# A change to a kernel

A Trainium2 kernel in raw Bass for eight cores. Each change is traced through the code before it is run; then its result is given, and at the end why.

## The reference

~~~python
import jax, jax.numpy as jnp
from jax import lax
import numpy as np
D_MODEL = 1024
BATCH = 8
SEQ = 2048
DEPTH = 1
DEC_BATCH = 16
DEC_SEQ = 64
PAST_LEN = 1024
CHUNK = 64
N_HEADS = 16
HEAD_DIM = 64
ATTN_DIM = N_HEADS * HEAD_DIM
CONV_DIM = 1024
CONV_WIDTH = 3
D_FF = 2816
Q_BLOCK = 128
N_MOD = 9
EPS = 1e-6
OFF_Q = 0
OFF_K = OFF_Q + ATTN_DIM
OFF_V = OFF_K + ATTN_DIM
OFF_F = OFF_V + ATTN_DIM
OFF_B = OFF_F + N_HEADS
OFF_C = OFF_B + CONV_DIM
OFF_X = OFF_C + CONV_DIM
OFF_GA = OFF_X + CONV_DIM
OFF_GC = OFF_GA + ATTN_DIM
IN_COLS = OFF_GC + CONV_DIM
MIX_DIM = ATTN_DIM
kernel_name = "fox_shortconv_macaron_adaln_stream"
def rmsnorm(x, g):
    xf = x.astype(jnp.float32)
    y = xf * lax.rsqrt(jnp.mean(xf * xf, axis=-1, keepdims=True) + EPS)
    return (y * g.astype(jnp.float32)).astype(x.dtype)
def modulate(h, shift, scale):
    return h * (1 + scale[:, None, :]) + shift[:, None, :]
def swiglu(h, w_in, w_out):
    a, b = jnp.split(h @ w_in, 2, axis=-1)
    return (jax.nn.silu(a) * b) @ w_out
def fox_attention(q, k, v, logf, past_k, past_v, past_logf):
    B, H, T, _ = q.shape
    P = past_k.shape[2]
    k_all = jnp.concatenate([past_k.astype(k.dtype), k], axis=2)
    v_all = jnp.concatenate([past_v.astype(v.dtype), v], axis=2)
    F = jnp.cumsum(jnp.concatenate([past_logf.astype(jnp.float32), logf], axis=-1), axis=-1)
    k_pos = jnp.arange(P + T)
    q_pos = P + jnp.arange(T)
    Fq = F[..., P:]
    scale = HEAD_DIM ** -0.5
    def attend(args):
        qb, Fqb, qpb = args
        s = jnp.einsum('bhqd,bhkd->bhqk', qb, k_all, preferred_element_type=jnp.float32) * scale
        s = s + (Fqb[..., :, None] - F[..., None, :])
        s = jnp.where(k_pos[None, :] <= qpb[:, None], s, -jnp.inf)
        p = jax.nn.softmax(s, axis=-1)
        return jnp.einsum('bhqk,bhkd->bhqd', p.astype(v_all.dtype), v_all)
    if T <= Q_BLOCK:
        return attend((q, Fq, q_pos))
    nb = T // Q_BLOCK
    qb = q.reshape(B, H, nb, Q_BLOCK, HEAD_DIM).transpose(2, 0, 1, 3, 4)
    Fqb = Fq.reshape(B, H, nb, Q_BLOCK).transpose(2, 0, 1, 3)
    qpb = q_pos.reshape(nb, Q_BLOCK)
    o = lax.map(attend, (qb, Fqb, qpb))
    return o.transpose(1, 2, 0, 3, 4).reshape(B, H, T, HEAD_DIM)
def short_conv(u, past_u, w):
    T = u.shape[1]
    up = jnp.concatenate([past_u.astype(u.dtype), u], axis=1)
    y = w[0] * up[:, 0:T]
    for j in range(1, CONV_WIDTH):
        y = y + w[j] * up[:, j:j + T]
    return y, up[:, -(CONV_WIDTH - 1):]
def encoder_layer(x, c, past_k, past_v, past_logf, past_u,
                  w_ada, b_ada, g_ffn1, w_ffn1_in, w_ffn1_out, g_mix, w_in, b_f,
                  conv_w, w_out, g_ffn2, w_ffn2_in, w_ffn2_out):
    B, T, _ = x.shape
    mod = jax.nn.silu(c) @ w_ada + b_ada
    sh1, sc1, gt1, sh2, sc2, gt2, sh3, sc3, gt3 = jnp.split(mod, N_MOD, axis=-1)
    h = modulate(rmsnorm(x, g_ffn1), sh1, sc1)
    x = x + 0.5 * gt1[:, None, :] * swiglu(h, w_ffn1_in, w_ffn1_out)
    h = modulate(rmsnorm(x, g_mix), sh2, sc2)
    z = h @ w_in
    def heads(a):
        return a.reshape(B, T, N_HEADS, HEAD_DIM).transpose(0, 2, 1, 3)
    q = heads(z[..., OFF_Q:OFF_K])
    k = heads(z[..., OFF_K:OFF_V])
    v = heads(z[..., OFF_V:OFF_F])
    logf = jax.nn.log_sigmoid((z[..., OFF_F:OFF_B] + b_f).astype(jnp.float32)).transpose(0, 2, 1)
    o_attn = fox_attention(q, k, v, logf, past_k, past_v, past_logf)
    o_attn = o_attn.transpose(0, 2, 1, 3).reshape(B, T, ATTN_DIM)
    u = z[..., OFF_C:OFF_X] * z[..., OFF_X:OFF_GA]
    conv_y, new_u = short_conv(u, past_u, conv_w)
    o_conv = z[..., OFF_B:OFF_C] * conv_y
    m = (jax.nn.sigmoid(z[..., OFF_GA:OFF_GC]) * o_attn
         + jax.nn.sigmoid(z[..., OFF_GC:IN_COLS]) * o_conv)
    x = x + gt2[:, None, :] * (m @ w_out)
    h = modulate(rmsnorm(x, g_ffn2), sh3, sc3)
    x = x + 0.5 * gt3[:, None, :] * swiglu(h, w_ffn2_in, w_ffn2_out)
    return x, k, v, logf, new_u
def setup_inputs(seed: int = 0) -> dict:
    key = jax.random.key(seed)
    ks = jax.random.split(key, 24)
    f32 = jnp.float32
    nrm = lambda k, s, sc: jax.random.normal(k, s, f32) * sc
    gain = lambda k, s: 1.0 + 0.05 * jax.random.normal(k, s, f32)
    return {
        "x_prompt": nrm(ks[0], (BATCH, SEQ, D_MODEL), 1.0),
        "x_sample": nrm(ks[1], (DEC_BATCH, DEC_SEQ, D_MODEL), 1.0),
        "cache_k": nrm(ks[2], (DEPTH, DEC_BATCH, N_HEADS, PAST_LEN, HEAD_DIM), 1.0),
        "cache_v": nrm(ks[3], (DEPTH, DEC_BATCH, N_HEADS, PAST_LEN, HEAD_DIM), 1.0),
        "cache_logf": jax.nn.log_sigmoid(2.5 + jax.random.normal(ks[4], (DEPTH, DEC_BATCH, N_HEADS, PAST_LEN), f32)),
        "state_conv": nrm(ks[5], (DEPTH, DEC_BATCH, CONV_WIDTH - 1, CONV_DIM), 1.0),
        "c_prompt": nrm(ks[6], (BATCH, D_MODEL), 1.0),
        "c_sample": nrm(ks[7], (DEC_BATCH, D_MODEL), 1.0),
        "w_ada": nrm(ks[8], (DEPTH, D_MODEL, N_MOD * D_MODEL), D_MODEL ** -0.5),
        "b_ada": nrm(ks[9], (DEPTH, N_MOD * D_MODEL), 0.02),
        "g_ffn1": gain(ks[10], (DEPTH, D_MODEL)),
        "w_ffn1_in": nrm(ks[11], (DEPTH, D_MODEL, 2 * D_FF), D_MODEL ** -0.5),
        "w_ffn1_out": nrm(ks[12], (DEPTH, D_FF, D_MODEL), D_FF ** -0.5),
        "g_mix": gain(ks[13], (DEPTH, D_MODEL)),
        "w_in": nrm(ks[14], (DEPTH, D_MODEL, IN_COLS), D_MODEL ** -0.5),
        "b_f": jax.random.uniform(ks[15], (DEPTH, N_HEADS), f32, 1.0, 4.0),
        "conv_w": nrm(ks[16], (DEPTH, CONV_WIDTH, CONV_DIM), CONV_WIDTH ** -0.5),
        "w_out": nrm(ks[17], (DEPTH, MIX_DIM, D_MODEL), MIX_DIM ** -0.5),
        "g_ffn2": gain(ks[18], (DEPTH, D_MODEL)),
        "w_ffn2_in": nrm(ks[19], (DEPTH, D_MODEL, 2 * D_FF), D_MODEL ** -0.5),
        "w_ffn2_out": nrm(ks[20], (DEPTH, D_FF, D_MODEL), D_FF ** -0.5),
        "g_final": gain(ks[21], (D_MODEL,)),
    }
def reference(x_prompt, x_sample, cache_k, cache_v, cache_logf, state_conv, c_prompt, c_sample,
              w_ada, b_ada, g_ffn1, w_ffn1_in, w_ffn1_out, g_mix, w_in, b_f, conv_w, w_out,
              g_ffn2, w_ffn2_in, w_ffn2_out, g_final):
    Bp = x_prompt.shape[0]
    empty_kv = jnp.zeros((Bp, N_HEADS, 0, HEAD_DIM), x_prompt.dtype)
    empty_f = jnp.zeros((Bp, N_HEADS, 0), jnp.float32)
    zero_u = jnp.zeros((Bp, CONV_WIDTH - 1, CONV_DIM), x_prompt.dtype)
    xp, xs = x_prompt, x_sample
    kp, vp, fp, up, ksm, vsm, fsm, usm = [], [], [], [], [], [], [], []
    for l in range(DEPTH):
        w = (w_ada[l], b_ada[l], g_ffn1[l], w_ffn1_in[l], w_ffn1_out[l], g_mix[l], w_in[l], b_f[l],
             conv_w[l], w_out[l], g_ffn2[l], w_ffn2_in[l], w_ffn2_out[l])
        xp, k_, v_, f_, u_ = encoder_layer(xp, c_prompt, empty_kv, empty_kv, empty_f, zero_u, *w)
        kp.append(k_); vp.append(v_); fp.append(f_); up.append(u_)
        xs, k_, v_, f_, u_ = encoder_layer(xs, c_sample, cache_k[l], cache_v[l], cache_logf[l],
                                           state_conv[l], *w)
        ksm.append(k_); vsm.append(v_); fsm.append(f_); usm.append(u_)
    y_prompt = rmsnorm(xp, g_final)
    y_sample = rmsnorm(xs, g_final)
    return (y_prompt, y_sample,
            jnp.stack(kp), jnp.stack(vp), jnp.stack(fp), jnp.stack(up),
            jnp.stack(ksm), jnp.stack(vsm), jnp.stack(fsm), jnp.stack(usm))
~~~

## The kernel

This version passes the check below. Parts that the changes do not touch are left out, as marked.

~~~python
import struct
import numpy as np
import concourse.bass as bass
import concourse.mybir as mybir
from concourse.bass_utils import run_bass_kernel_spmd
from contextlib import ExitStack
F32 = mybir.dt.float32
BF16 = mybir.dt.bfloat16
AF = mybir.ActivationFunctionType
ALU = mybir.AluOpType
NCORES = 8
D = 1024
NT = 2176
NPR = 2048
# ... lines 15 to 29 left out
MASKVAL = -30000.0
# ... lines 31 to 52 left out
class Prog:
# ... lines 54 to 69 left out
    def _collect(self, eng_sem, reads, writes, waits, is_pe):
        need = {}
        def add(tok):
# ... lines 73 to 79 left out
        for b in reads:
            add(b.w)
        for b in writes:
            add(b.w)
            for s, v in b.r.items():
                add((s, v))
        for t in waits:
            add(t)
        return need
    def _update(self, tok, reads, writes):
        s, v = tok
        for b in reads:
# ... lines 92 to 96 left out
    def _push(self, eng, fn, need, sem, tok):
        rec = (eng, fn, need, sem, tok)
        self.ops[eng].append(rec)
        self.order.append(rec)
    def op(self, eng, fn, reads=(), writes=(), waits=()):
        ex = [b for b in reads if b.excl]
        if ex:
            writes = list(writes) + [b for b in ex if b not in writes]
        s = self.esem[eng]
        if eng == "gpsimd" and s.count > 0:
            waits = list(waits) + [(s, s.count)]
        need = self._collect(s, reads, writes, waits, eng == "tensor")
        s.count += 1
        tok = (s, s.count)
        self._update(tok, reads, writes)
        self._push(eng, fn, need, s, tok)
        return tok
    def dma(self, eng, fn, reads=(), writes=(), waits=(), sem=None):
        if sem is None:
            lst = self.dsems.setdefault(eng, [])
            if len(lst) < 12:
                lst.append(Sem(self, "d_%s%d" % (eng, len(lst)), 16))
# ... lines 119 to 121 left out
        need = self._collect(None, reads, writes, waits, False)
# ... lines 123 to 127 left out
        self._update(tok, reads, writes)
# ... lines 129 to 138 left out
    def prune(self):
# ... lines 140 to 142 left out
        for eng, fn, need, sem, tok in self.order:
            st = state[eng]
            left = [(s, v) for s, v in need.items() if st.get(s, 0) < v]
            keep = []
            for s, v in left:
# ... lines 148 to 158 left out
                if not implied:
                    keep.append((s, v))
            for s, v in left:
                if st.get(s, 0) < v:
                    st[s] = v
                for s3, v3 in know.get((s, v), {}).items():
# ... lines 165 to 170 left out
            out[eng].append((fn, keep, sem))
# ... lines 172 to 188 left out
class Ring:
# ... lines 190 to 196 left out
    def add(self, key, slot, src, n):
        self.plan.append((key, slot, src, n))
# ... lines 199 to 209 left out
    def done(self, key):
        self.released.add(key)
        self.pump()
def build_program():
# ... lines 214 to 244 left out
    with ExitStack() as ctx:
        P = Prog(nc, ctx)
        RX = P.sb("RX", [128, XTOT], F32)
        H = P.sb("H", [128, 8, NT], BF16)
        RG = P.sb("RG", [128, 11 * NT], BF16)
# ... lines 250 to 257 left out
        ident_bf = P.sb("ident_bf", [128, 128], BF16)
        maskneg = P.sb("maskneg", [128, 128], BF16)
# ... lines 260 to 274 left out
        PB = [P.ps("pb%d" % i, [128, 512]) for i in range(8)]
        PBB = [Buf("pb%d" % i, excl=True) for i in range(8)]
# ... lines 277 to 305 left out
        PT = [RG[:, 8 * NT + i * 512:8 * NT + (i + 1) * 512] for i in range(4)]
# ... lines 307 to 318 left out
        XB = [[Buf("x%d_%d" % (k, t)) for t in range(5)] for k in range(8)]
# ... lines 320 to 323 left out
        B_const = Buf("const")
# ... lines 325 to 331 left out
        def alias_seed(bufs, srcs):
            toks = {}
            for sbuf in srcs:
# ... lines 335 to 337 left out
                for s_, v_ in sbuf.r.items():
                    toks[s_] = max(toks.get(s_, 0), v_)
            for b_ in bufs:
                for s_, v_ in toks.items():
# ... lines 342 to 352 left out
        def plan_j(name, w, j, slot):
            ring.add((name, j), slot, rows(w, j), 2048)
        def plan_ada(kind, slots):
            for q in range(4):
                ring.add(("ada", kind, q), slots[q], rows(w_ada, kind * 4 + q), 2048)
        def plan_wo(name, w, half, slots):
            for q in range(6):
                j0 = half * 11 + 2 * q
                nj = 2 if q < 5 else 1
                ring.add((name, half, q), slots[q],
# ... lines 363 to 387 left out
        for c in range(8):
            for g in range(4):
                ring.add(("in", c, g), aslots[(4 * c + g) % 6], rows(w_in, 4 * c + g), 2048)
        for q in range(4):
            ring.add(("wout", q), [3, 6, 4, 5][q],
# ... lines 393 to 401 left out
        def mm(items, reads, writes, skip=False):
            def fn(e, items=items):
                ins = None
                for (o, l, r, st, sp) in items:
# ... lines 406 to 410 left out
            return P.op("tensor", fn, reads=reads, writes=writes)
        def act(out, in_, func, reads, writes, bias=None, scale=None):
# ... lines 413 to 417 left out
            return P.op("scalar", lambda e: e.activation(out=out, in_=in_, func=func, **kw),
                        reads=reads, writes=writes)
        def vec(fn, reads, writes):
            return P.op("vector", fn, reads=reads, writes=writes)
# ... lines 422 to 449 left out
        P.op("gpsimd", lambda e: e.memset(ones_bf[:], 1.0), writes=[B_const])
        P.op("gpsimd", lambda e: e.memset(zer_bf[:], 0.0), writes=[B_const])
        P.op("gpsimd", lambda e: e.affine_select(out=ident_bf[:], in_=zer_bf[:], pattern=[[-1, 128]],
                                                  compare_op=ALU.not_equal, fill=1.0, base=0,
                                                  channel_multiplier=1), reads=[B_const], writes=[B_const])
        P.op("gpsimd", lambda e: e.affine_select(out=maskneg[:], in_=zer_bf[:], pattern=[[1, 128]],
                                                  compare_op=ALU.is_ge, fill=MASKVAL, base=0,
                                                  channel_multiplier=-1), reads=[B_const], writes=[B_const])
        for hh in range(2):
            P.op("gpsimd", lambda e, hh=hh: e.tensor_copy(out=mask2[:, hh * 64:(hh + 1) * 64], in_=maskneg[:, 0:64]),
                 reads=[B_const], writes=[B_const])
            P.op("gpsimd", lambda e, hh=hh: e.affine_select(
                out=mask2[:, 128 + hh * 64:192 + hh * 64], in_=zer_bf[:, 0:64], pattern=[[1, 64]],
                compare_op=ALU.is_ge, fill=MASKVAL, base=64, channel_multiplier=-1),
                reads=[B_const], writes=[B_const])
            P.op("gpsimd", lambda e, hh=hh: e.affine_select(
                out=mask2[:, 128 + hh * 64:192 + hh * 64], in_=mask2[:, 128 + hh * 64:192 + hh * 64],
                pattern=[[0, 64]], compare_op=ALU.is_ge, fill=MASKVAL, base=-64, channel_multiplier=1),
                reads=[B_const], writes=[B_const])
# ... lines 469 to 478 left out
        def split_rows(Nb, n, R, HM, bN, bR, bH):
            def pool(fn, reads, writes):
                return P.op("gpsimd", fn, reads=reads, writes=writes)
# ... lines 482 to 487 left out
        def cached_sum(s, hf):
            t0 = hf * 512
            P.dma("sync", lambda e: e.dma_start(out=cA[hf], in_=lfc[s, :, t0:t0 + 512]), writes=[B_cA[hf]])
            def body():
# ... lines 492 to 499 left out
                P.dma("sync", lambda e: e.dma_start(
                    out=fcd[:, :, s, t0:t0 + 512].rearrange("r h t -> h r t"), in_=cH), reads=[B_cH], writes=[b_])
                B_fcd.append(b_)
# ... lines 503 to 510 left out
        def ada_kind(kind):
            bank = stat_bank()
            for q in range(4):
# ... lines 514 to 518 left out
                items = []
                for j2 in range(2):
                    jj = 2 * q + j2
                    items += [(PB[bank][:, jj * 3:jj * 3 + 3], v[:, j2, k, :], CSB[:, k * 3:k * 3 + 3],
                               k == 0, k == 7) for k in range(8)]
                mm(items, [sb_, B_csb], [PBB[bank]])
# ... lines 525 to 527 left out
            vec(lambda e: e.tensor_tensor(out=MOD[:, sl24], in0=PB[bank][:, 0:24], in1=BADA[:, sl24], op=ALU.add),
                [PBB[bank], B_bada], [B_mod[kind]])
            if kind in (1, 4, 7):
                a = {1: 0, 4: 1, 7: 2}[kind]
                vec(lambda e: e.scalar_tensor_tensor(
                    out=DER[:, a * 24:(a + 1) * 24], in0=MOD[:, sl24], scalar=1.0,
                    in1=G3[:, a * 24:(a + 1) * 24], op0=ALU.add, op1=ALU.mult),
# ... lines 535 to 549 left out
        def n_stats(tb):
            n = TBS[tb][1]
            bank = nbank[tb] = stat_bank()
            mm([(PB[bank][:, 0:n], ones_bf[:], SQB[k][:, 0:n], k == 0, k == 7) for k in range(8)],
               B_sq + [B_const], [PBB[bank]])
            act(LNT[:, 0:n], PB[bank][:, 0:n], AF.Ln, [PBB[bank]], [B_lnt], bias=EPS, scale=1.0 / D)
            act(PB[bank][:, 0:n], LNT[:, 0:n], AF.Exp, [B_lnt], [PBB[bank]], scale=-0.5)
        def n_mod(tb, k, a_idx, sh_kind):
# ... lines 558 to 562 left out
            for (lo, ln_, seq_) in segs(tb):
                vec(lambda e, lo=lo, ln_=ln_, seq_=seq_: e.scalar_tensor_tensor(
                    out=TW[i][:, lo:lo + ln_], in0=x_[:, lo:lo + ln_], scalar=der_ap(a_idx, k, seq_),
                    in1=PB[bank][:, lo:lo + ln_], op0=ALU.mult, op1=ALU.mult),
                    [XB[k][tb], PBB[bank], B_der[a_idx]], [B_tw[i]])
            for (lo, ln_, seq_) in segs(tb):
                act(H[:, k, t0 + lo:t0 + lo + ln_], TW[i][:, lo:lo + ln_], AF.Identity,
                    [B_tw[i], B_mod[sh_kind]], [HB[k][tb]], bias=mod_ap(sh_kind, k, seq_), scale=1.0)
        def n_final(tb, k):
# ... lines 572 to 577 left out
            if k % 4 == 3:
                o = XOFF[tb] + (k - 3) * n
                out_toks.append(P.dma("sync", lambda e: e.dma_start(out=yT[:, o:o + 4 * n], in_=RX[:, o:o + 4 * n]),
                                      reads=[XB[q][tb] for q in range(k - 3, k + 1)]))
# ... lines 582 to 606 left out
        def out_evict(tb, mo, bank, gate_ap, gate_buf):
            x_ = xt(mo, tb)
            for (lo, ln_, seq_) in segs(tb):
                vec(lambda e, lo=lo, ln_=ln_, seq_=seq_: e.scalar_tensor_tensor(
                    out=x_[:, lo:lo + ln_], in0=PB[bank][:, lo:lo + ln_], scalar=gate_ap(mo, seq_),
                    in1=x_[:, lo:lo + ln_], op0=ALU.mult, op1=ALU.add),
# ... lines 613 to 646 left out
        def ada_slice(q):
            bank = (4, 5, 6, 4)[q]
            items = []
            rd = [B_csb]
            for i_, kind in enumerate((1, 0)):
                sl_, sb_ = ada_early[(kind, q)]
                rd.append(sb_)
                v = sl_.rearrange("p (j k n) -> p j k n", j=2, k=8)
                for j2 in range(2):
                    o = i_ * 6 + j2 * 3
                    items += [(PB[bank][:, o:o + 3], v[:, j2, k, :], CSB[:, k * 3:k * 3 + 3], k == 0, k == 7)
                              for k in range(8)]
            mm(items, rd, [PBB[bank]])
            for i_, kind in enumerate((1, 0)):
                sl_ = slice(kind * 24 + q * 6, kind * 24 + q * 6 + 6)
                vec(lambda e, sl_=sl_, i_=i_: e.tensor_tensor(
                    out=MOD[:, sl_], in0=PB[bank][:, i_ * 6:i_ * 6 + 6], in1=BADA[:, sl_], op=ALU.add),
                    [PBB[bank], B_bada], [B_mod[kind]])
            vec(lambda e: e.scalar_tensor_tensor(
                out=DER[:, q * 6:q * 6 + 6], in0=MOD[:, 24 + q * 6:30 + q * 6], scalar=1.0,
                in1=G3[:, q * 6:q * 6 + 6], op0=ALU.add, op1=ALU.mult), [B_mod[1], B_g3], [B_der[0]])
# ... lines 668 to 704 left out
        many = lambda what, lo, hi: [(what, k) for k in range(lo, hi)]
# ... lines 706 to 746 left out
        def spill_x(tb):
            n = TBS[tb][1]
            sl_ = slice(XOFF[tb], XOFF[tb] + 8 * n)
            spill[tb] = P.dma("sync", lambda e: e.dma_start(out=xs[:, sl_], in_=RX[:, sl_]),
                              reads=[XB[k][tb] for k in range(8)])
# ... lines 752 to 767 left out
        B_pt = [Buf() for _ in range(4)]
# ... lines 769 to 783 left out
        alias_seed(flat(MB) + B_pt + [B_u, B_upad, B_fhs[1], B_ft1s[1], B_ft2s[1]], allg)
# ... lines 785 to 794 left out
        def f_block(tb):
# ... lines 796 to 804 left out
            pend.add(bank)
            def logits():
                vec(lambda e: e.tensor_scalar(out=FT1[:, 0:n], in0=PB[bank][0:16, 0:n], scalar1=BFt[0:16, 0:1],
                                              scalar2=None, op0=ALU.add), [PBB[bank], B_bf], [B_ft1])
# ... lines 809 to 818 left out
            def last_sums():
                vec(lambda e: e.scalar_tensor_tensor(out=FLF[:, 0:n], in0=FT1[:, 0:n], scalar=0.0, in1=FT2[:, 0:n],
                                                     op0=ALU.min, op1=ALU.subtract), [B_ft1, B_ft2], [B_flf])
                out_toks.append(P.dma("sync", lambda e: e.dma_start(out=lfo[:, t0:t0 + n], in_=FLF[:, 0:n]),
                                      reads=[B_flf]))
# ... lines 824 to 836 left out
                P.dma("gpsimd", lambda e: e.dma_start(out=fd[:, :, t0:t0 + n].rearrange("r h t -> h r t"),
                                                    in_=FH[:, :, 0:n]), reads=[B_fh], writes=[B_fd[tb]])
# ... lines 839 to 846 left out
        def row_loads(c):
            st = c % 2
            q_ = "gpsimd" if c == 0 else "sync"
            P.dma(q_, lambda e: e.dma_start(out=q_aug[st][64:65, :, :], in_=fd[0:1, 2 * c:2 * c + 2, :]),
                  reads=B_fd + [B_qone[st]], writes=[B_qrow[st]])
            P.dma(q_, lambda e: e.dma_start(out=k_aug[st][65:68, :, :], in_=fd[:, 2 * c:2 * c + 2, :]),
                  reads=B_fd + [B_kone[st]], writes=[B_krow[st]])
        def cache_loads(c):
# ... lines 855 to 859 left out
            for s in range(2):
                P.dma("sync", lambda e, s=s: e.dma_start(
                    out=kc_aug[65:68, s, :, :], in_=fcd[:, 2 * c:2 * c + 2, s, :]),
                    reads=B_fcd + [B_kcone], writes=[B_kcrow[s]])
# ... lines 864 to 866 left out
        def later(n, fn):
            due.append((gs[0] + n, fn))
# ... lines 869 to 881 left out
        def proj_units(c, g, half, tb, evict, mark=None, last=False):
            t0, n = TBS[tb]
            st = {}
            def part(lo, hi):
# ... lines 886 to 888 left out
                mm([(PB[b][:, 0:n], v[:, half, k, :], H[:, k, t0:t0 + n], k == 0, k == 7) for k in range(lo, hi)],
# ... lines 890 to 893 left out
            def u2():
# ... lines 895 to 897 left out
                pend.add(st["b"])
                later(1, lambda: (evict(st["b"]), pend.discard(st["b"])))
                if mark is not None:
                    marks.add(mark)
            cost = 4 * n / 512.0
            return [(cost, u1), (cost, u2)]
        def v_units(c, tg, last=False):
            tiles = list(range(tg * 4, min(17, tg * 4 + 4)))
            st_ = c % 2
            box = {}
            def part(tl):
                sl_, sb_ = ring.get(("in", c, 0))
                v = sl_.rearrange("p (a k n) -> p a k n", a=2, k=8)
                b = box["b"]
# ... lines 912 to 916 left out
            def evict():
                b = box["b"]
# ... lines 919 to 926 left out
                out_toks.append(P.dma("sync", lambda e: e.dma_start(
                    out=vo[c * 128:(c + 1) * 128, tiles[0] * 128:(tiles[0] + nt_) * 128],
                    in_=STG[i][:, 0:nt_ * 128]), reads=[B_stg[i]]))
            def u1():
                box["b"] = nxt_of("p", P_BANKS)
# ... lines 932 to 934 left out
            def fin():
                if last:
                    ring.done(("in", c, 0))
                pend.add(box["b"])
                later(1, lambda: (evict(), pend.discard(box["b"])))
# ... lines 940 to 945 left out
        def k_units(c, tb):
            st_ = c % 2
            t0, n = TBS[tb]
            def evict(b):
# ... lines 950 to 956 left out
                out_toks.append(P.dma("sync", lambda e: e.dma_start(
                    out=kTo[c * 128:(c + 1) * 128, t0:t0 + n], in_=STG[i][:, 0:n]), reads=[B_stg[i]]))
# ... lines 959 to 986 left out
        def conv_units(c):
# ... lines 988 to 990 left out
                    out=U[:, 2050:2182].rearrange("p (s r) -> p s r", s=2)[:, :, 0:2], in_=sctv[:, c, :, :]),
                    [B_sct], [B_u])
            for tb in range(5):
                t0, n = TBS[tb]
                def ev_c(b, tb=tb, n=n):
                    if tb == 0:
                        pads()
                    act(TW[T_C][:, 0:n], PB[b][:, 0:n], AF.Copy, [PBB[b]], [B_tw[T_C]])
                def ev_x(b, tb=tb, t0=t0, n=n):
                    if tb < 4:
                        vec(lambda e: e.tensor_tensor(out=U[:, 2 + t0:2 + t0 + n], in0=PB[b][:, 0:n],
                                                      in1=TW[T_C][:, 0:n], op=ALU.mult),
                            [PBB[b], B_tw[T_C]], [B_u])
                        w = 512
                    else:
                        vec(lambda e: e.tensor_tensor(
                            out=U[:, 2050:2182].rearrange("p (s r) -> p s r", s=2)[:, :, 2:66],
                            in0=PB[b][:, 0:128].rearrange("p (s r) -> p s r", s=2),
                            in1=TW[T_C][:, 0:128].rearrange("p (s r) -> p s r", s=2), op=ALU.mult),
                            [PBB[b], B_tw[T_C]], [B_u])
                        vec(lambda e: e.tensor_copy(
                            out=cvv[:, c, :, :],
                            in_=U[:, 1984:2182].rearrange("p (s r) -> p s r", s=3)[:, :, 64:66]), [B_u], [B_cvo])
                        w = 130
                    o = UOFF[tb]
                    cy = TW[T_CY]
                    vec(lambda e: e.tensor_scalar(out=cy[:, 0:w], in0=U[:, o:o + w], scalar1=CWH[:, c * 3:c * 3 + 1],
                                                  scalar2=None, op0=ALU.mult), [B_u, B_cwh], [B_tw[T_CY]])
                    for j in (1, 2):
                        vec(lambda e, j=j: e.scalar_tensor_tensor(
                            out=cy[:, 0:w], in0=U[:, o + j:o + j + w], scalar=CWH[:, c * 3 + j:c * 3 + j + 1],
                            in1=cy[:, 0:w], op0=ALU.mult, op1=ALU.add), [B_u, B_tw[T_CY], B_cwh], [B_tw[T_CY]])
                def ev_b(b, n=n, tb=tb):
                    cy = TW[T_CY]
                    if tb < 4:
                        vec(lambda e: e.tensor_tensor(out=TW[T_M][:, 0:n], in0=PB[b][:, 0:n], in1=cy[:, 0:n],
                                                      op=ALU.mult), [PBB[b], B_tw[T_CY]], [B_tw[T_M]])
                    else:
                        vec(lambda e: e.tensor_tensor(
                            out=TW[T_M][:, 0:128].rearrange("p (s r) -> p s r", s=2),
                            in0=PB[b][:, 0:128].rearrange("p (s r) -> p s r", s=2),
                            in1=cy[:, 0:132].rearrange("p (s r) -> p s r", s=2)[:, :, 0:64], op=ALU.mult),
                            [PBB[b], B_tw[T_CY]], [B_tw[T_M]])
                def ev_g(b, n=n, tb=tb, t0=t0):
                    act(TW[T_GC][:, 0:n], PB[b][:, 0:n], AF.Tanh, [PBB[b]], [B_tw[T_GC]], scale=0.5)
                    first = (c, tb) not in attn_done
                    conv_done.add((c, tb))
                    if first:
                        vec(lambda e: e.scalar_tensor_tensor(
                            out=mv[:, c, t0:t0 + n], in0=TW[T_GC][:, 0:n], scalar=1.0, in1=TW[T_M][:, 0:n],
                            op0=ALU.add, op1=ALU.mult), [B_tw[T_GC], B_tw[T_M]], [MB[c][tb]])
                    else:
                        vec(lambda e: e.scalar_tensor_tensor(
                            out=TW[T_M][:, 0:n], in0=TW[T_GC][:, 0:n], scalar=1.0, in1=TW[T_M][:, 0:n],
                            op0=ALU.add, op1=ALU.mult), [B_tw[T_GC], B_tw[T_M]], [B_tw[T_M]])
                        vec(lambda e: e.tensor_tensor(
                            out=mv[:, c, t0:t0 + n], in0=TW[T_M][:, 0:n], in1=mv[:, c, t0:t0 + n], op=ALU.add),
                            [B_tw[T_M], MB[c][tb]], [MB[c][tb]])
                lst = tb == 4
                units += proj_units(c, 2, 0, tb, ev_c)
                units += proj_units(c, 2, 1, tb, ev_x, last=lst)
                units += proj_units(c, 3, 1, tb, ev_b)
                units += proj_units(c, 3, 0, tb, ev_g, last=lst)
            return units
        def kv_units(c):
            units = []
            for tb in range(5):
                units += k_units(c, tb)
                units += v_units(c, tb, last=(tb == 4))
            return units
        def prompt_steps(c, qb, hh, o_box):
            st_ = c % 2
            qa, ka, va = q_aug[st_], k_aug[st_], v_ext[st_]
            q0 = qb * 512
            nt_ = 4 * qb + 4
            steps = []
            for i in range(nt_):
                r = i - 4 * qb
                lo = max(r, 0) * 128
                box = {}
# ... lines 1071 to 1085 stand in the diff
                    ob = o_box["b"]
                    ov = PB[ob][:, 0:264].rearrange("p (j d) -> p j d", j=4)
                    p = box["p"]
                    items = [(ov[:, j, 0:65], PT[p][:, j * 128:(j + 1) * 128], va[:, i, hh, 0:65],
                              i == 0 and j == 0, i == 4 * qb + j) for j in range(lo // 128, 4)]
                    mm(items, [B_v[st_][i // 4], B_vone[st_], B_pt[p]], [PBB[ob]], skip=True)
                    if i == nt_ - 1:
                        finish(c, qb, hh, ob)
                steps.append(((512 - lo) / 512.0 + 0.25, S, E, V))
            return steps
        obx = {}
        def finish(c, qb, hh, ob):
            if hh == 0:
                obx[(c, qb)] = rot["ob"] % 2
                rot["ob"] += 1
            x_ = obx[(c, qb)]
            rr = (qb + hh) % 2
            ov = PB[ob][:, 0:264].rearrange("p (j d) -> p j d", j=4)
            rc = REC[:, rr * 4:rr * 4 + 4]
            vec(lambda e: e.reciprocal(out=rc, in_=ov[:, :, 64]), [PBB[ob]], [B_rec[rr]])
            vec(lambda e: e.tensor_tensor(out=OB[x_][:, :, hh * 64:(hh + 1) * 64], in0=ov[:, :, 0:64],
                                          in1=rc.unsqueeze(2).to_broadcast([128, 4, 64]), op=ALU.mult),
                [PBB[ob], B_rec[rr]], [B_ob[x_]])
            if hh == 1:
                later(3, lambda: transpose_out(c, qb, x_, 4))
        def transpose_out(c, tb, x_, nt_):
            b = nxt_of("p", P_BANKS)
            pv = PB[b][:, 0:256].bitcast(BF16)
            def fn(e):
                ins = None
                for j in range(nt_):
                    ins = e.transpose(pv[:, j * 128:(j + 1) * 128], OB[x_][:, j, :], ident_bf[:])
                return ins
            P.op("tensor", fn, reads=[B_ob[x_], B_const], writes=[PBB[b]])
            pend.add(b)
            later(1, lambda: (gate_out(c, tb, b), pend.discard(b)))
        def gate_out(c, tb, b):
            t0, n = TBS[tb]
            while ("ga", c, tb) not in marks:
                side_one()
            run_due_for_ga(c, tb)
            pv = PB[b][:, 0:256].bitcast(BF16)
            first = (c, tb) not in conv_done
            attn_done.add((c, tb))
            if first:
                vec(lambda e: e.scalar_tensor_tensor(
                    out=mv[:, c, t0:t0 + n], in0=TA[:, t0:t0 + n], scalar=1.0, in1=pv[:, 0:n],
                    op0=ALU.add, op1=ALU.mult), [B_ta[tb], PBB[b]], [MB[c][tb]])
            else:
                vec(lambda e: e.scalar_tensor_tensor(
                    out=TW[T_A][:, 0:n], in0=TA[:, t0:t0 + n], scalar=1.0, in1=pv[:, 0:n],
                    op0=ALU.add, op1=ALU.mult), [B_ta[tb], PBB[b]], [B_tw[T_A]])
                vec(lambda e: e.tensor_tensor(out=mv[:, c, t0:t0 + n], in0=TW[T_A][:, 0:n],
                                              in1=mv[:, c, t0:t0 + n], op=ALU.add),
                    [B_tw[T_A], MB[c][tb]], [MB[c][tb]])
        ga_evicted = set()
        def run_due_for_ga(c, tb):
            assert (c, tb) in ga_evicted, (c, tb)
        def sample_steps(c, s, x_box):
            st_ = c % 2
            qa, ka, va = q_aug[st_], k_aug[st_], v_ext[st_]
            qc = NPR + SQ * s
            o_box = {}
            steps = []
            for part in range(3):
                box = {}
                def S(part=part, box=box):
                    b = box["b"] = nxt_of("s", S_BANKS)
                    if part < 2:
                        items = [(PB[b][:, (i * 2 + hh) * 64:(i * 2 + hh + 1) * 64],
                                  kc_aug[0:68, s, hh, (part * 4 + i) * 128:(part * 4 + i + 1) * 128],
                                  qa[0:68, hh, qc:qc + SQ], True, True) for i in range(4) for hh in range(2)]
                        mm(items, [B_kc, B_kcrow[s], B_kcone] + [B_q[st_][hh][4] for hh in range(2)] +
                           [B_qrow[st_], B_qone[st_]], [PBB[b]])
                    else:
                        items = [(PB[b][:, hh * 64:(hh + 1) * 64], ka[0:68, hh, NPR:NPR + 128],
                                  qa[0:68, hh, qc:qc + SQ], hh == 0, False) for hh in range(2)]
                        items.append((PB[b][:, 0:128], ident_bf[:], mask2[:, s * 128:(s + 1) * 128], False, True))
                        mm(items, [B_k[st_][hh][4] for hh in range(2)] + [B_q[st_][hh][4] for hh in range(2)] +
                           [B_krow[st_], B_kone[st_], B_qrow[st_], B_qone[st_], B_const], [PBB[b]], skip=True)
                def E(part=part, box=box):
                    w = 512 if part < 2 else 128
                    p = box["p"] = rot["pt"] % 4
                    rot["pt"] += 1
                    act(PT[p][:, 0:w], PB[box["b"]][:, 0:w], AF.Exp, [PBB[box["b"]]], [B_pt[p]])
                def V(part=part, box=box):
# ... lines 1172 to 1174 left out
                    p = box["p"]
                    if part < 2:
                        items = [(PB[ob][:, 0:132], PT[p][:, i * 128:(i + 1) * 128],
                                  vc_ext[:, s, part * 4 + i, :, :].rearrange("p h d -> p (h d)"),
                                  part == 0 and i == 0, False) for i in range(4)]
                        mm(items, [B_vc, B_vcone, B_pt[p]], [PBB[ob]])
                    else:
                        mm([(PB[ob][:, 0:132], PT[p][:, 0:128], va[:, 16, :, :].rearrange("p h d -> p (h d)"),
                             False, True)], [B_v[st_][4], B_vone[st_], B_pt[p]], [PBB[ob]])
                        sample_finish(c, s, ob, x_box)
                steps.append((1.0 if part < 2 else 0.4, S, E, V))
# ... lines 1186 to 1211 left out
        def ga_wrap(c, tb):
            us = ga_units(c, tb)
            def ev_mark(c=c, tb=tb):
                ga_evicted.add((c, tb))
# ... lines 1216 to 1275 left out
        for c in range(8):
            xb = {}
            for qb in range(4):
# ... lines 1279 to 1281 left out
                if qb == 0:
                    for s in range(2):
                        all_steps += [(c,) + s_ for s_ in sample_steps(c, s, xb)]
                    all_steps.append((c, 0.0, None, None, lambda c=c: (cache_loads(c + 1) if c < 7 else None)))
# ... lines 1286 to 1351 left out
        out_toks.append(P.dma("sync", lambda e: e.dma_start(out=cvo, in_=CVO[:, :]), reads=[B_cvo]))
# ... lines 1353 to 1366 left out
        alias_seed(allg, flat(MB) + B_pt + [B_u, B_upad])
# ... lines 1368 to 1396 left out
def _prep(x_prompt, x_sample, cache_k, cache_v, cache_logf, state_conv, c_prompt, c_sample,
# ... lines 1398 to 1416 left out
    for c in range(8):
        for g in groups:
            t = np.stack([wk[:, :, o + c * 128:o + (c + 1) * 128] for o in g], axis=0)
            parts.append(t.transpose(2, 0, 1, 3).reshape(128, 2048))
# ... lines 1421 to 1431 left out
    for c in range(NCORES):
# ... lines 1433 to 1445 left out
        in_maps.append(m)
# ... lines 1447 to 1488 left out
~~~

## The check

Each version is built for the chip and then run in the instruction-level simulator with its race detector on. The run must end, and the outputs must be finite and agree with the reference within bounds. A version can fail by a data race, a semaphore race, a deadlock, NaN or inf, wrong values, a read of memory that it has not written, or a refusal by the build. The simulator fills memory that was never written with NaN and refuses most reads of bytes that still belong to an earlier tile. The race detector takes semaphore waits and drains, with what follows from them, as order. Queue order serves between TensorE's matmuls and transposes, except in the row-tile case below; on another engine it does not order a compute instruction's write after an earlier compute instruction's read, whatever the distance. It also counts as data races, when nothing orders them, two engines on one PSUM bank and 32-partition quadrant, reads included; two matmuls from different row tiles of one tiling mode into one bank and quadrant; and two Pool instructions in which different Q7 cores both read or both write the same 16 partitions, the cores being counted from each operand's start partition. A wait on an engine's compute instruction covers its earlier compute instructions. Most reads of SBUF or PSUM bytes last written under another tensor's name are refused, padding included.

## Change 1, to the kernel above

~~~diff
--- before.py
+++ after.py
@@ -1071,15 +1071,18 @@
                 def S(i=i, r=r, lo=lo, box=box):
                     b = box["b"] = nxt_of("s", S_BANKS)
                     items = [(PB[b][:, lo:512], ka[0:68, hh, i * 128:(i + 1) * 128],
-                              qa[0:68, hh, q0 + lo:q0 + 512], True, r < 0)]
-                    if r >= 0:
-                        items.append((PB[b][:, lo:lo + 128], ident_bf[:], maskneg[:], False, True))
+                              qa[0:68, hh, q0 + lo:q0 + 512], True, True)]
                     mm(items, [B_k[st_][hh][i // 4], B_krow[st_], B_kone[st_], B_q[st_][hh][qb], B_qrow[st_],
                                B_qone[st_], B_const], [PBB[b]])
-                def E(lo=lo, box=box):
+                def E(r=r, lo=lo, box=box):
                     p = box["p"] = rot["pt"] % 4
                     rot["pt"] += 1
                     act(PT[p][:, lo:512], PB[box["b"]][:, lo:512], AF.Exp, [PBB[box["b"]]], [B_pt[p]])
+                    if r >= 0:
+                        P.op("gpsimd", lambda e: e.affine_select(
+                            out=PT[p][:, lo:lo + 128], in_=PT[p][:, lo:lo + 128], pattern=[[1, 128]],
+                            compare_op=ALU.is_ge, fill=0.0, base=0, channel_multiplier=-1),
+                            reads=[B_pt[p]], writes=[B_pt[p]])
                 def V(i=i, lo=lo, box=box):
                     if i == 0:
                         o_box["b"] = nxt_of("o", O_BANKS)
~~~

### Trace

1. The diff, in order.
- `S`: the score matmul into `PB[b][:, lo:512]` gets flags `True, True`; the `ident_bf`/`maskneg` matmul for `r >= 0` goes. Touches the `S_BANKS` bank.
- `E`: gains `r=r`; after the Exp, a GpSimd `affine_select` runs in place on `PT[p][:, lo:lo + 128]` with `fill=0.0`, reads and writes `B_pt[p]`. Touches `RG`, the gpsimd semaphore.

2. Indices. qb=0: i=0..3, r=0..3, lo=0,128,256,384. qb=1: i=0..3 give r=-4..-1, no select; i=4 gives r=0, lo=0. qb=3, i=15: r=3, lo=384, columns 384:512. The slice lies inside `PT[p][:, lo:512]`, which the Exp of the same step has just written under the name `RG`. `r`, `lo` are default arguments and `p` is local to `E`, so the lambda binds per step.

3. PSUM. One matmul starts and ends its group over `lo:512`; the Exp reads exactly those columns. No wait goes with the removed matmul: the `mm` read list is unchanged, `B_const` included. `maskneg` still feeds `mask2`.

4. Legality. `PT` is a slice of `RG`, SBUF, bf16, all 128 partitions from 0, so GpSimd touches no PSUM. Input and output start on the same partition, so each Q7 core keeps its own 16 partitions. The operand is 128 contiguous elements, matching `pattern=[[1, 128]]`.

5. Predicate. `base=0`, `channel_multiplier=-1`, step 1 give column − partition ≥ 0. Partition is the key, column the query: `in_` is kept for query ≥ key, otherwise 0.0. `maskneg` has the same predicate, so the same triangle is removed. The last column summed by `va[:, i, hh, 0:65]` sees the zeros, and the denominator is right.

6. Order, forward. Does the select wait for the Exp, and `V` for the select? `act` writes `B_pt[p]`; in `_collect`, `for b in reads: add(b.w)` gives the select the scalar token. `V` lists `B_pt[p]` among its reads and gets the gpsimd token. `V` uses `box["p"]`, so `E` is traced before it.

7. Order, reuse. The next Exp on slot p, four `rot["pt"]` steps later, writes `B_pt[p]`: `add(b.w)` takes the gpsimd token and the loop over `b.r` takes the token of `V`. Lines 73 to 79 and 92 to 96 are left out.

8. Pool neighbours. The Trainium skill, "GPSIMD Engine Reference", states that consecutive Pool instructions are no barrier between cores. The line `if eng == "gpsimd" and s.count > 0: waits = list(waits) + [(s, s.count)]` makes each select wait for the previous Pool op. Gpsimd DMAs (`fd` store, `row_loads(0)`) share the queue but touch no `PT` bytes. Every wait names a token issued earlier in trace order, so no cycle forms.

9. What does the Exp now see above the diagonal? Before, −30000 was added in PSUM and the Exp gave 0. Now it takes the raw score plus the augmented rows 64:68, which carry Fq − Fk. For a future key F has fallen further, so Fq − Fk is positive: the sum of −logf over up to 127 positions of the diagonal block. `act(..., AF.Exp, ...)` has no bias and no scale. bf16 and fp32 both overflow past an argument of about 88.7, which needs a mean −logf near 0.7 over 127 tokens, less with the q·k term.

10. Size of −logf. It equals softplus(−(z + b_f)), with `b_f` uniform in [1, 4] over 16 heads; the smallest is near 1.2. `sc2` and `sh2` have standard deviation about 0.6 (silu of a unit normal has mean square about 0.36). So z has a per-sequence, per-head constant of deviation about 0.6 from the shift, and token noise of about 1.17. A head at mean +1.2 gives mean −logf about 0.37, a sum of 47. A mean of 0 gives about 0.85, a sum of 108; the threshold 0.7 sits near mean +0.3. For b_f≈1.2 that is a 1.5-sigma offset, about 7 % per sequence. Over 8 sequences and the few low heads, roughly one such pair is expected; pairs at mean 0.4 to 0.5 also cross in some of the 16 diagonal blocks, helped by q·k. An inf in `PT` at the corner (key near 127, query near 0) is therefore likely on some core.

11. Does the inf survive? The select replaces those elements with 0.0 rather than multiplying, and `V` waits for it, so the outputs may stay finite. The inf is still written by the Exp and read by the select. Whether the simulator stops at a non-finite intermediate, the Trainium skill does not say; the failure list includes NaN or inf.

12. Weighing. Order, legality and the mask close in steps 3 to 8; the riskiest access, the in-place select, is covered by `add(b.w)`. The one fault left is the overflow of step 10, independent of schedule but dependent on the drawn `b_f` and shifts. The forecast is an inf at the Exp of a diagonal block, with a pass as the alternative if no head overflows or the inf is tolerated until it is overwritten.

Verdict before the run: it produces NaN or inf (chance of passing: 36 in 100).

### Result

The version produced NaN or inf.

~~~text
NonfiniteError: dt.float32@pb0_set:[[512, 128], [1, 512]]_acted has 6 nonfinite elements, 0.0091552734375%
~~~

## Trying a fix

Step 10 found this. The message's `pb0` is one of the `PB` banks, `acted` marks the `AF.Exp` on it, and 6 nonfinite of 128 × 512 elements is its 0.00916 %. The diagonal block needs a finite ceiling before the Exp; GpSimd cannot reach PSUM, so VectorE supplies it.

~~~diff
--- before.py
+++ after.py
@@ -1076,4 +1076,8 @@
                                B_qone[st_], B_const], [PBB[b]])
                 def E(r=r, lo=lo, box=box):
+                    if r >= 0:
+                        vec(lambda e: e.tensor_scalar(
+                            out=PB[box["b"]][:, lo:lo + 128], in0=PB[box["b"]][:, lo:lo + 128], scalar1=80.0,
+                            scalar2=None, op0=ALU.min), [PBB[box["b"]]], [PBB[box["b"]]])
                     p = box["p"] = rot["pt"] % 4
                     rot["pt"] += 1
~~~

Every diagonal argument is at most 80, so the Exp stays near 5.5e34, finite in bf16 and fp32, before the select zeroes the future keys. Allowed pairs have Fq − Fk at most 0 and a small q·k term, so they are not clipped. `PBB` orders matmul, clamp and Exp on the bank. The remaining risks are the immediate `scalar1` and a fault behind the first, perhaps in the new Pool work on `PT`; neither looks likely. Chance of passing: 86 in 100.

The patched version passed the check.

The run confirms that a finite ceiling before the Exp removes the nonfinite result and that the select then gives the right triangle; the patched version was not run on a chip. The patch cures the overflow and keeps the GpSimd mask. It gives up a direct step from matmul to Exp: each diagonal block gains a VectorE `min` on its bank. `sample_steps` still masks with `mask2` before its Exp, so it needs nothing.

## Why change 1 failed

The deciding rule comes from the message: the simulator stops at a non-finite activation result, whatever would overwrite it later. In the passing kernel `MASKVAL` = −30000, added in PSUM by the second matmul, came before the Exp and made it 0 for every future key.

On a chip, likely only the checker objects: the overflowing elements lie in the triangle that `fill=0.0` replaces before `V` reads `PT` (not run).

The trace in hindsight. No fault of order stood behind the overflow. Step 9 decided the case by asking what the Exp sees above the diagonal, and step 10 sized the overflow; 88.7/127 ≈ 0.70, 0.37 × 127 ≈ 47 and 0.85 × 127 ≈ 108 recount correctly. The result settles two doubts: the drawn inputs do overflow, and the simulator stops at a non-finite intermediate, at the Exp itself, before the select of step 11 runs. Steps 6 and 7 rested on left-out lines of `add` and `_update`, step 9 inferred the contents of rows 64:68 from `row_loads` and the reference, and step 10 was an estimate of the random draws. The first run ended on the inf and left the ordering open. The patched version keeps the select and passes with the race detector on, which bears out steps 5 to 8.

To carry over. When a causal mask moves from before an Exp without max subtraction to after it, bound the Exp's argument at the masked positions, bias terms such as Fq − Fk included, against the fp32 limit of about 88.7. The simulator stops at the non-finite activation result even if a later select would overwrite it.
